# Gated layer with stick-breaking and sliding-window attention and output projection

A Trainium2 kernel in Tile, and a series of changes to it. Each change is traced through the code, then its result is given.

The sequence is handled in two halves of two 512-column groups, `halves = ([2, 3], [0, 1])`; normalised inputs and weights are split into a float32r high part and a low part, and `project` and `seven` accumulate three matmuls per k slice in PSUM. `window` and `stick` compute the two attentions, the gates are multiplied onto their outputs, and `finish` does the output projections and the last norm. Gate column tiles `pairs0` to 25 are taken two at a time: `pair_weights` builds the operands `t1`, `t3`, `t2` and `t4`, and `seven` forms the four output blocks from seven products, with `in_line` stepping the generators so that one pair's weights overlap the previous pair's products. Tile derives semaphores and slots from the accesses; PE follows code order throughout, and in the lines printed DVE follows it only inside the `manual_schedule` block of `in_line`.

## The inputs

The reference program's inputs, by name, type and shape:

~~~text
x: float32 [1, 2048, 1024]
meta_tokens: float32 [16, 1024]
norm_gain: float32 [1, 1024]
w_in: float32 [1, 1024, 6400]
w_branch_sb: float32 [1, 512, 1024]
w_branch_swa: float32 [1, 1024, 1024]
w_out: float32 [1, 1024, 1024]
attn_sinks: float32 [1, 16]
final_norm_gain: float32 [1024]
~~~

## The kernel

This version passes the check below. Parts that the changes do not touch are left out, as marked.

~~~python
from contextlib import ExitStack
import concourse.bass as bass
import concourse.tile as tile
from concourse import mybir
from concourse._compat import with_exitstack
F32 = mybir.dt.float32
F32R = mybir.dt.float32r
I32 = mybir.dt.int32
BF16 = mybir.dt.bfloat16
AF = mybir.ActivationFunctionType
ALU = mybir.AluOpType
AX = mybir.AxisListType
PSUM = bass.MemoryType.PSUM
DRAM = bass.MemoryType.DRAM
P = 128
D = 1024
KT = D // P
SEQ = 2048
NM = 16
GT = 512
RW = GT + NM
NB = SEQ // P
EPS = 1e-6
LT = 5
REST = ((11, 14), (16, 18))
PLAIN = 18
XS = 4
QB = 4
MID = 3
XP = (3, 7)
HS = True
SR = (1.05, 1.09)
ULAG = 3
AB = 6
QW = 6.0
C_SBQ, C_SBK, C_SBV, C_SWQ, C_SWK, C_SWV, C_SBZ, C_SWZ, C_GSB, C_GSW = (
    0, 512, 1024, 1536, 2560, 2688, 2816, 3328, 4352, 5376)
def f32(ap):
    return ap.bitcast(F32)
@with_exitstack
def tile_kernel(ctx, tc, x, xt, meta, metat, gain, w_in, w_sb, w_sw, w_out, sinks, fgain,
                cost, sint, ident_c, sel_c, out):
    nc = tc.nc
    V, A, G, T = nc.vector, nc.scalar, nc.gpsimd, nc.tensor
    def DMA(dst, src):
        nc.sync.dma_start(*(t.bitcast(F32) if t.dtype == F32R else t for t in (dst, src)))
    ctx.enter_context(tc.manual_schedule(engines={mybir.EngineType.PE}))
    cp = ctx.enter_context(tc.tile_pool(name="const", bufs=1, side="left"))
    dp = ctx.enter_context(tc.tile_pool(name="dram", bufs=1, space=DRAM))
    pp = ctx.enter_context(tc.tile_pool(name="ps", bufs=1, space=PSUM))
    def ps(tag):
        return pp.tile([P, 512], F32, tag=tag, name="ps_" + tag, bufs={"g": 2, "z": 2, "zm": 1, "t": 2, "o": 1}[tag])
    A.preload_act_table_set("natural_log_exp_and_others")
    ident = cp.tile([P, P], F32, name="ident")
    gn = cp.tile([P, KT], F32, name="gn")
    sel = cp.tile([P, 2, P], I32, name="sel")
    skb = cp.tile([P, 16], F32, name="skb")
    def late_consts():
        for i in range(2):
            DMA(sel[:, i, :], sel_c)
        DMA(skb, sinks.to_broadcast([P, 16]))
    vm = cp.tile([P, 4, P], F32R, name="vm")
    wm = [cp.tile([P, GT], F32R, name=f"wm{i}") for i in range(2)]
    vn = cp.tile([P, 4], F32, name="vn")
    vf = cp.tile([P, 16], F32, name="vf")
    mx = cp.tile([P, KT, 48], F32R, name="mx")
    mcs = cp.tile([P, 40], F32, name="mcs")
    for t in (vm, mx):
        V.memset(f32(t), 0.0)
    def dram(name, shape, dt=F32):
        return dp.tile(shape, dt, tag=name, name=name)
# ... lines 72 to 84 left out
    def split(h, l, src):
        if hsplit[0]:
            A.copy(h, src)
        else:
            G.tensor_scalar(h, src, 1.0, 1.0, op0=ALU.mult, op1=ALU.mult)
        (V if vsplit[0] else G).tensor_tensor(l, src, f32(h), op=ALU.subtract)
    def evac_split(h, l, acc, scale=1.0):
        A.activation(h, acc, AF.Copy, scale=scale)
        V.scalar_tensor_tensor(l, acc, scale, f32(h), op0=ALU.mult, op1=ALU.subtract)
    def rsqrt(r, ssq, pool, mid=lambda: None, t=None):
# ... lines 95 to 98 left out
        if t is None:
            t = pool.tile([P, 4], F32, tag="nwt", name="nwt", bufs=2)[:r.shape[0], :r.shape[1]]
# ... lines 101 to 105 left out
    def weave(main, side, ratio, credit=0.0):
        for c in main:
            clock[0] += c
            credit = min(credit + c * ratio, 6.0)
            while credit > 0:
                n = next(side, None)
                if n is None:
                    credit = float("-inf")
# ... lines 114 to 119 left out
    def chain(*gens):
        for g in gens:
            yield from g
    def drain(*gens):
        for _ in chain(*gens):
            pass
    wp = ctx.enter_context(tc.tile_pool(name="w", bufs=1, side="right"))
    kept = {}
    put_off, ready = [], {}
    def load(c0, w=w_in):
        raw = wp.tile([P, KT, P], F32, tag="raw", name="raw", bufs=2)[:, :w.shape[2], :]
        DMA(raw, w[c0 // P])
        return raw
    def weights(c0, w=w_in, raw=None, split=split):
# ... lines 134 to 136 left out
        wh, wl = (wp.tile([P, KT, P], F32R, tag=t, name=t, bufs=3)[:, :n, :] for t in ("wh", "wl"))
# ... lines 138 to 152 left out
    def rings():
        lp = cst.enter_context(tc.tile_pool(name="cl", bufs=1, side="left"))
        return lambda dt=F32R: lp.tile([P, GT], dt, tag="L", name="ringl", bufs=32)
# ... lines 156 to 172 left out
    def finish(ringl, osw, first):
        cp = cst.enter_context(tc.tile_pool(name="wb", bufs=1, side="right"))
        banks = iter(range(1 << 30))
        def bank():
            return ps("gzt"[next(banks) % 3])
        def ringr(n, dt=F32R):
            return cp.tile([P, GT], dt, tag=f"R{n}", name="ringr", bufs=16)
        def small(tag, bufs):
            return cp.tile([P, GT], F32, tag=tag, name=tag, bufs=bufs)
        fg = cp.tile([P, D], F32, name="fg")
        DMA(fg, fgain.to_broadcast([P, D]))
        small("gt", 3), ringr(0), ringr(1)
        cp.tile([P, 48], F32, name="padr")
        def project(acc, ws, ox):
            nk = len(ox)
            for k in range(nk):
                (wh, wl), (h, l) = ws, ox[k]
                T.matmul(acc, lhsT=wh[:, k, :], rhs=h, start=k == 0, stop=False)
                T.matmul(acc, lhsT=wh[:, k, :], rhs=l, start=False, stop=False)
                T.matmul(acc, lhsT=wl[:, k, :], rhs=h, start=False, stop=k == nk - 1)
        for half, groups in enumerate(halves):
            part, merged, wo = {}, {}, {}
            def out_weights(k, ch):
                raw = small("a", AB)
                DMA(raw, w_out[0, k * P:(k + 1) * P, ch * GT:(ch + 1) * GT])
                h, l = wo[k, ch] = ringr(ch), ringr(ch)
                A.copy(h, raw)
                V.tensor_tensor(l, raw, f32(h), op=ALU.subtract)
# ... lines 201 to 203 left out
            for d, g in order:
                if d == 4 and g == groups[0]:
                    osb = gated(*((zs, None) if half == 0 else (od, zs)), [(k, g) for g in groups for k in range(4)], lambda: ringr(1), lambda: small("a", AB))
                if d not in ws_of:
                    ws_of[d] = first if half == d == 0 else weights(d * P, w_sw)
                ws = ws_of[d]
                acc = bank()
# ... lines 211 to 228 left out
            for g in groups:
                for ts_ in ((0, 1, 2), (3,)) if g == groups[0] else ((0, 1), (2, 3)):
                    res, ssq = {}, {}
                    end = (half, g, ts_[-1]) == (1, groups[1], 3)
                    for ch in range(2):
                        cs = slice(ch * GT, (ch + 1) * GT)
                        for t in ts_:
                            row = g * GT + t * P
                            if ch == 0:
                                res[t] = cp.tile([P, D], F32, tag="xr", name="res", bufs=3)
                                DMA(res[t], x[row:row + P, :])
                            acc = bank()
                            ts = slice(t * P, (t + 1) * P)
# ... lines 242 to 248 left out
                            sq = cp.tile([P, GT], mybir.dt.bfloat16, tag="a", name="sq", bufs=AB)
                            if ch == 0:
                                ssq[t] = cp.tile([P, 2], F32, tag="ssq", name="ssq2", bufs=4)
# ... lines 252 to 255 left out
                            if end and t == 3:
                                V.tensor_tensor(r, r, fg[:, cs], op=ALU.mult)
                                if ch == 0:
                                    s0 = cp.tile([P, 1], F32, tag="rs", name="rs2", bufs=4)
                                    V.tensor_scalar(s0, ssq[t][:, 0:1], 1.0 / D, EPS, op0=ALU.mult, op1=ALU.add)
                    for t in ts_:
                        row = g * GT + t * P
                        if end and t == 3:
                            s1 = ssq[t][:, 1:2]
                            rs, u = (cp.tile([P, 1], F32, tag="rs", name="rs2", bufs=4) for _ in range(2))
# ... lines 266 to 272 left out
                            V.tensor_scalar(b, b, rs, u, op0=ALU.mult, op1=ALU.mult)
                            DMA(out[row:row + P, GT:], b)
                            A.activation(a, a, AF.Copy, scale=u)
                            DMA(out[row:row + P, :GT], a)
                            continue
                        V.tensor_tensor(ssq[t][:, 0:1], ssq[t][:, 0:1], ssq[t][:, 1:2], op=ALU.add)
                        rs = cp.tile([P, 1], F32, tag="rs", name="rs2", bufs=4)
                        rsqrt(rs, ssq[t][:, 0:1], cp)
                        for ch in range(2):
                            cs = slice(ch * GT, (ch + 1) * GT)
                            V.scalar_tensor_tensor(res[t][:, cs], res[t][:, cs], rs, fg[:, cs], op0=ALU.mult, op1=ALU.mult)
                        DMA(out[row:row + P, :], res[t])
                if half == 0:
                    g2 = halves[1][g - groups[0]]
# ... lines 287 to 289 left out
    xp = fst.enter_context(tc.tile_pool(name="x", bufs=1, side="right"))
    tp = fst.enter_context(tc.tile_pool(name="tmp", bufs=1, side="right"))
    xh, xl = {}, {}
    def tmp(dt=F32, rows=P):
        return tp.tile([rows, GT], dt, tag="tmp", name="tmp", bufs=7)
    def ring_x(dt=F32):
        return tp.tile([P, GT], dt, tag="xs", name="xs", bufs=XS)
    def sums():
        return tp.tile([P, 2, 4], F32, tag="ssq", name="ssq", bufs=3)
    def squares(src, rows, n):
        ssq = sums()
        for i in range(n):
            for f in range(2):
                t = ring_x()
                DMA(t[:rows], src[i * rows:(i + 1) * rows, f * GT:(f + 1) * GT])
                A.activation(t[:rows], t[:rows], AF.Square, accum_out=ssq[:rows, f, i:i + 1])
        return ssq
    def scales(ssq, rows, n, tag="rs", mid=lambda: None):
        V.tensor_tensor(ssq[:rows, 0, :n], ssq[:rows, 0, :n], ssq[:rows, 1, :n], op=ALU.add)
        rs = tp.tile([P, 4], F32, tag=tag, name="rs", bufs=2)
        rsqrt(rs[:rows, :n], ssq[:rows, 0, :n], tp, mid)
        return rs
    def spread(rs, rows, n):
        acc = ps("t")
        for i in range(n):
            T.transpose(acc[:, i * rows:(i + 1) * rows], rs[:rows, i:i + 1].to_broadcast([rows, P]), ident[:rows, :rows])
        return acc[:, :n * rows]
    def scale_rows(rs, rb=None):
        if rb is None:
            rb = tp.tile([P, GT], F32, tag="rb", name="rb", bufs=1)
        A.copy(rb, spread(rs, P, 4))
        return rb
    def x_tiles(key, n):
        xh[key] = xp.tile([P, KT, GT], F32R, tag=f"xh{n}", name="xh")
        xl[key] = xp.tile([P, KT, GT], F32R, tag=f"xl{n}", name="xl")
    def normal(g, k, t, rb):
        V.scalar_tensor_tensor(t, t, gn[:, k:k + 1], rb, op0=ALU.mult, op1=ALU.mult)
        A.copy(xh[g][:, k, :], t)
        yield
        V.tensor_tensor(xl[g][:, k, :], t, f32(xh[g][:, k, :]), op=ALU.subtract)
    def prep(g, rs, rb=None):
        x_tiles(g, g % 2)
        if rb is None:
            rb = scale_rows(rs)
        for k in range(KT):
            t = ring_x()
            DMA(t, xt[g, k])
            drain(normal(g, k, t, rb))
    def prep_meta(rs):
        t = ring_x()[:, :KT * NM].rearrange("p (k t) -> p k t", k=KT)
        DMA(t, metat.rearrange("(k p) t -> p k t", p=P))
        rows = spread(rs, NM, 1)
        V.tensor_tensor(t, t, gn.unsqueeze(2).to_broadcast([P, KT, NM]), op=ALU.mult)
        V.tensor_tensor(t, t, rows.unsqueeze(1).to_broadcast([P, KT, NM]), op=ALU.mult)
        yield
        A.copy(mx[:, :, 0:NM], t)
        V.tensor_tensor(mx[:, :, 32:], t, f32(mx[:, :, 0:NM]), op=ALU.subtract)
    def gemm(acc, w, g, pm=None):
        wh, wl = w
        for k in range(KT):
# ... lines 350 to 352 left out
            if k < KT - 1 or pm is not None:
                yield 0.65
        if pm is not None:
            gemm_meta(pm, w)
    def gemm_meta(pm, w):
        for k in range(KT):
            for t in w:
                T.matmul(pm[:48, :P], lhsT=mx[:, k, :], rhs=t[:, k, :], start=k == 0 and t is w[0],
                         stop=k == KT - 1 and t is w[1])
    def meta_sum(pm):
        t = tp.tile([NM, P], F32, tag="ms", name="ms", bufs=2)
        A.copy(t, pm[32:48, :P])
        V.tensor_tensor(t, pm[0:NM, :P], t, op=ALU.add)
        return t
    def meta_cols(ms, bank="zm"):
        tr = ps(bank)
        T.transpose(tr[:, :NM], ms, ident[:NM, :NM])
        return tr[:, :NM]
    def col_tile(w, g, use, first=False, bank="g", mbank="zm"):
        acc = ps(bank)
        pm = ps(mbank) if first else None
        yield from gemm(acc, w, g, pm)
        use(g, acc, None if pm is None else meta_sum(pm))
        yield 0.65
    spare = [False]
    held_ms = {}
    def load_held():
        for p in range(2):
            held_ms[p] = tp.tile([NM, P], F32, tag="msh", name="msh", bufs=2)
            DMA(held_ms[p], msd[p])
        pending.extend(held)
    def low(acc):
        return acc.bitcast(F32R) if spare[0] else tmp(F32R)
# ... lines 386 to 392 left out
                def later():
                    mc = meta_cols(held_ms[p] if p < 2 else ms, "t" if p < 2 else "zm")
                    h, l = tmp(F32R)[:, :NM], tmp(F32R)[:, :NM]
                    A.copy(h, mc)
                    V.tensor_tensor(l, mc, f32(h), op=ALU.subtract)
                    for i, t in enumerate((h, l)):
                        DMA(kd[p][3][i][:, GT:], t)
                pending.append(later)
        return weights(C_SBK + p * P), use, True
    def sb_q(p):
        def use(g, acc, ms):
            h, l = tmp(F32R), low(acc)
            evac_split(h, l, acc, 0.125)
            DMA(qd[p][g][0], h)
            DMA(qd[p][g][1], l)
        return weights(C_SBQ + p * P), use, False
    def to_rows(acc, hv, lv):
        t = tmp()
        A.copy(t, acc)
        def later():
            tr = ps("zm")
            for i in range(4):
                T.transpose(tr[:, i * P:(i + 1) * P], t[:, i * P:(i + 1) * P], ident)
            evac_split(hv, lv, tr.rearrange("p (b a d) -> p b a d", b=4, a=2))
        return later
    def meta_rows(ms, hv, lv):
        mv = ms.rearrange("p (a d) -> p a d", a=2)
        A.copy(hv, mv)
        V.tensor_tensor(lv, mv, f32(hv), op=ALU.subtract)
    pending, soon, late = [], [], []
    def flush(queue):
        todo = queue[:]
        del queue[:]
        for f in todo:
            f()
    def flush_all():
        while soon or late or pending:
            for queue in (soon, late, pending):
                flush(queue)
    def sb_v(p):
        def use(g, acc, ms):
# ... lines 434 to 438 left out
            def join(nxt):
                V.tensor_tensor(d[:, GT - 1:], nxt, t[:, GT - 1:], op=ALU.subtract)
                if g % 2 == 0:
                    A.copy(vn[:, p:p + 1], t[:, 0:1])
            def rows():
# ... lines 444 to 446 left out
                if g < 2:
                    vt = wp.tile([P, 4, 2, P], F32R, tag="raw", name="vt", bufs=2)
                else:
                    vt = tp.tile([P, 4, 2, P], F32R, tag="vt", name="vt", bufs=1)
# ... lines 451 to 472 left out
                def turned():
                    tr = ps("t")
                    T.transpose(tr[:32, :P], md, ident)
                    A.copy(vm[0:32, p], tr[:32, :P])
                    V.tensor_tensor(vm[64:96, p], tr[:32, :P], f32(vm[0:32, p]), op=ALU.subtract)
                    A.copy(vm[32:64, p], f32(vm[0:32, p]))
                    rows()
# ... lines 480 to 486 left out
    def gate(c0, dst, silu):
        def use(g, acc, ms):
            e = tmp()
            A.activation(e, acc, AF.Sigmoid)
            if silu:
                V.tensor_tensor(e, acc, e, op=ALU.mult)
            DMA(dst[g], e)
        return weights(c0), use, False
    def sums_of_x(bp, groups):
# ... lines 496 to 498 left out
        for t in ("s4h", "s4l"):
            bp.tile([P, KT // 2, P], F32R, tag=t, name=t, bufs=2)
        for n in ("t4", "t1", "t3", "t2"):
            q[n] = [bp.tile([P, KT // 2, GT], F32R, tag=n + e, name=n + e) for e in "hl"]
        def whole(n, k):
            t = tmp()
            V.tensor_tensor(t, f32(q[n][0][:, k, :]), f32(q[n][1][:, k, :]), op=ALU.add)
            return t
        def parted(n, k, t):
            h, l = (u[:, k, :] for u in q[n])
            A.copy(h, t)
            V.tensor_tensor(l, t, f32(h), op=ALU.subtract)
        ks = range(KT // 2)
        held = [], []
        for k in ks:
            b11, b12, b22 = (whole(n, k) for n in ("11", "12", "22"))
            t3, t1 = ring_x(), ps(("t", "t", "o", "zm")[k])
            V.tensor_tensor(t3, b22, b12, op=ALU.subtract)
            V.tensor_tensor(b22, t3, b11, op=ALU.add)
            parted("t2", k, b22)
            V.tensor_tensor(t1, b12, b11, op=ALU.subtract)
            held[0].append(t1)
            held[1].append(t3)
        yield q
        for n, ts in zip(("t1", "t3"), held):
            for k in ks:
                parted(n, k, ts[k])
        for k in ks:
            b21, (t2h, t2l) = whole("21", k), (f32(t[:, k, :]) for t in q["t2"])
            V.tensor_tensor(b21, b21, t2h, op=ALU.subtract)
            V.tensor_tensor(b21, b21, t2l, op=ALU.subtract)
            held[0].append(b21)
        yield q
        for k, t in zip(ks, held[0][KT // 2:]):
            parted("t4", k, t)
        yield q
    def pair_weights(bp, ca, cb, plain):
        t1, t3, t2 = ([wp.tile([P, KT, P], F32R, tag=t, name=t, bufs=3) for t in ("wh", "wl")] for _ in range(3))
        t4 = [bp.tile([P, KT // 2, P], F32R, tag=t, name=t, bufs=2) for t in ("s4h", "s4l")]
        lo, hi = slice(0, KT // 2), slice(KT // 2, KT)
        key = w_in.name, ca, cb
        if key in kept:
            yield
            for ts, ks in zip((t1, t3, t2, t4), kept[key]):
                for t, k in zip(ts, ks):
                    DMA(t, k)
        else:
            a, b = load(ca), load(cb)
            s = tp.tile([P, KT, P], F32, tag="vt", name="s", bufs=1)
            def parts(hl, t):
                A.copy(hl[0], t)
                V.tensor_tensor(hl[1], t, f32(hl[0]), op=ALU.subtract)
            parts(t1, a)
            V.tensor_tensor(s[:, hi], a[:, lo], b[:, lo], op=ALU.subtract)
            V.tensor_tensor(s[:, lo], b[:, hi], s[:, hi], op=ALU.subtract)
            parts(t3, s)
            yield
            V.tensor_tensor(a[:, lo], a[:, lo], s[:, lo], op=ALU.add)
            V.tensor_tensor(a[:, hi], a[:, hi], s[:, lo], op=ALU.subtract)
            parts(t2, a)
            parts(t4, b[:, hi])
            if plain:
                t5 = [ring_x(F32R).rearrange("p (k c) -> p k c", k=KT // 2) for _ in range(2)]
                parts(t5, b[:, lo])
                for c in (ca, cb):
                    kept[w_in.name, c] = [dram(f"{e}_{w_in.name}_{c}", [P, KT, P], F32R) for e in "hl"]
                for k, t in zip(kept[w_in.name, ca], t1):
                    DMA(k, t)
                for k, t, u in zip(kept[w_in.name, cb], t5, t4):
                    DMA(k[:, lo], t)
                    DMA(k[:, hi], u)
            else:
                kept[key] = []
                for n, ts in enumerate((t1, t3, t2, t4)):
                    kept[key].append([dram(f"p{n}{e}_{ca}", list(t.shape), F32R) for e, t in zip("hl", ts)])
                    for k, t in zip(kept[key][n], ts):
                        DMA(k, t)
        w = {"22": t4}
        for (n, n2), t in ((("11", "12"), t1), (("s2", "s3"), t3), (("s1", "s4"), t2)):
            w[n], w[n2] = ([u[:, c] for u in t] for c in (lo, hi))
        return w
    def seven(w, b, tag, use, lead, between):
        def product(acc, n, m, first, last):
            (wh, wl), (bh, bl) = w[n], b[m]
            for k in range(KT // 2):
                for i, (l, r) in enumerate(((wh, bh), (wh, bl), (wl, bh))):
                    T.matmul(acc, lhsT=l[:, k, :], rhs=r[:, k, :], start=first and k == i == 0,
                             stop=k == KT // 2 - 1 and i == 2, skip_group_check=not (first and last))
        a0, p1 = ps("g"), tmp()
        product(a0, "11", "11", True, lead)
        A.copy(p1, a0)
        if lead:
            a3 = ps(tag)
            product(a3, "12", "21", True, True)
            t = tmp()
            V.tensor_tensor(t, a3, p1, op=ALU.add)
        yield
        a1, a2 = ps("z"), ps("t")
        u2, u3 = tmp(), tmp()
        product(a1, "s2", "t2", True, False)
        V.tensor_tensor(u2, a1, p1, op=ALU.add)
        if lead:
            between()
            use(0, 0, t)
            yield
        else:
            product(a0, "12", "21", False, True)
            use(0, 0, a0)
        a3 = ps(tag)
        product(a2, "s1", "t1", True, False)
        product(a1, "s3", "t3", False, True)
        V.tensor_tensor(u3, a1, p1, op=ALU.add)
        product(a3, "22", "t4", True, True)
        V.tensor_tensor(p1, a2, u3, op=ALU.add)
        V.tensor_tensor(u3, a3, u3, op=ALU.add)
        use(1, 1, p1)
        use(1, 0, u3)
        yield
        product(a2, "s4", "22", False, True)
        V.tensor_tensor(u2, a2, u2, op=ALU.add)
        use(0, 1, u2)
    def gate_pair(bp, ga, gb, groups, q, tag, plain, lead, between):
        tiles = ga, gb
        def use(m, n, t):
            c0, dst, silu, src = tiles[m]
            e = tmp()
            A.activation(e, t, AF.Sigmoid)
            if silu:
                V.tensor_tensor(e, t, e, op=ALU.mult)
            o = ring_x()
            DMA(o, src[groups[n]])
            V.tensor_tensor(e, e, o, op=ALU.mult)
            DMA(dst[groups[n]], e)
        w = yield from pair_weights(bp, ga[0], gb[0], plain)
        yield
        yield from seven(w, q, tag, use, lead, between)
    def in_line(pairs):
        for n, g in enumerate(pairs):
            if n == 0:
                next(g)
                next(g)
                yield n
                with tc.manual_schedule(engines={mybir.EngineType.DVE}):
                    next(g)
                    next(g)
                    next(pairs[1])
                    next(g)
            else:
                next(g)
                if n + 1 < len(pairs):
                    next(pairs[n + 1])
            if n + 1 < len(pairs):
                next(pairs[n + 1])
                next(pairs[n + 1])
            drain(g)
            yield n
    def tiles_by_tile(makes, groups, meta=False):
        for mk in makes:
            w, use, wants = mk()
            for n, g in enumerate(reversed(groups) if wants == "back" else groups):
                yield from lagged(col_tile(w, g, use, meta and wants and n == 0))
    def by_group(ts, groups):
        for g in groups:
            for w, use, _ in ts:
                yield from lagged(col_tile(w, g, use))
    def lagged(gen):
        for n, c in enumerate(gen):
            yield c
            if n in (2, 4, 6):
                flush({2: soon, 4: late, 6: pending}[n])
    waiting = []
    def then(f):
        if hold[0]:
            waiting.append(f)
        else:
            f()
    hold = [False]
    def window(half, groups, sp):
        kk = sp.tile([P, 4, 9 * P], F32R, name="kk")
        vv = sp.tile([P, 9, 2, P], F32R, name="vv")
        ct = sp.tile([P, 2 * GT], F32, name="ct")
        sn = sp.tile([P, 2 * GT], F32, name="sn")
        DMA(ct, cost[:, groups[0] * GT:(groups[0] + 2) * GT])
        DMA(sn, sint[:, groups[0] * GT:(groups[0] + 2) * GT])
        sp.tile([P, 2, GT], F32R, tag="q", name="q", bufs=QB)
        for t in ("ph", "pl", "ch", "cl"):
            sp.tile([P, 4, P], F32R, tag=t, name=t, bufs=1)
        sp.tile([P, 2, GT], F32, tag="os", name="os", bufs=1)
# ... lines 687 to 695 left out
        def rope(acc, c, s, t, u, scale):
            for o in range(0, P, 64):
                A.activation(u[o:o + 32], acc[o + 32:o + 64], AF.Copy, scale=scale)
                A.activation(u[o + 32:o + 64], acc[o:o + 32], AF.Copy, scale=scale)
            V.scalar_tensor_tensor(t, acc, scale, c, op0=ALU.mult, op1=ALU.mult)
            V.tensor_tensor(u, u, s, op=ALU.mult)
            V.tensor_tensor(t, t, u, op=ALU.add)
# ... lines 703 to 711 left out
        def cols(n):
            return slice(n * GT, (n + 1) * GT)
# ... lines 714 to 720 left out
                    def later():
                        t, u = (tmp()[:, :NM] for _ in range(2))
                        rope(meta_cols(ms, "t"), cm, sm, t, u, 1.0)
                        put_k(t, 8 * P, NM)
# ... lines 725 to 727 left out
            def use(g, acc, ms):
                n = g - groups[0]
                rows = to_rows(acc, vv[:, 4 * n:4 * n + 4, :, 0:64], vv[:, 4 * n:4 * n + 4, :, 64:128])
                def later():
                    rows()
                    if ms is not None:
                        meta_rows(ms, vv[:NM, 8, :, 0:64], vv[:NM, 8, :, 64:128])
                    if half == 0 and n == 0:
                        DMA(ksv, kk[:, :, 0:P])
                        DMA(vsv, vv[:, 0].rearrange("p a d -> p (a d)"))
                pending.append(later)
            return weights(C_SWV), use, True
        qs = {}
        def sw_q(p):
            def use(g, acc, ms):
# ... lines 743 to 745 left out
                q = sp.tile([P, 2, GT], F32R, tag="q", name="q", bufs=QB)
                def put_q():
                    for a in range(2):
                        r = slice(64 * a, 64 * a + 64)
                        o = slice(64 - 64 * a, 128 - 64 * a)
                        A.copy(q[r, a, :], t[r])
                        V.tensor_tensor(q[o, a, :], t[r], f32(q[r, a, :]), op=ALU.subtract)
# ... lines 753 to 755 left out
        def scores(s, g, i, st):
            kv = s // 2
            blk = 4 * (g - groups[0]) + i
            sc = sp.tile([P, 4, P + 1], F32, tag="sc", name="sc", bufs=4)
# ... lines 760 to 774 left out
            nm, den = (sp.tile([P, 4], F32, tag=t, name=t, bufs=2) for t in ("nm", "den"))
# ... lines 776 to 782 left out
        def differences(b):
# ... lines 784 to 786 left out
            V.tensor_tensor(t, w[:, :, :, 0:64], w[:, :, :, 64:], op=ALU.add)
            d = ring_x(F32R).rearrange("p (b a d) -> p b a d", b=2, a=2)
            A.copy(d[:, :, :, 0:64], t)
            V.tensor_tensor(d[:, :, :, 64:], t, f32(d[:, :, :, 0:64]), op=ALU.subtract)
            dv.extend([d[:, 0], d[:, 1]])
        def turn(s, g, i, st):
# ... lines 793 to 795 left out
            ph, pl, ch, cl = (sp.tile([P, 4, P], F32R, tag=t, name=t, bufs=1) for t in ("ph", "pl", "ch", "cl"))
# ... lines 797 to 801 left out
        def values(s, g, i, st):
            kv = s // 2
            blk = 4 * (g - groups[0]) + i
            if i == 0:
                os_[0] = sp.tile([P, 2, GT], F32, tag="os", name="os", bufs=1)
# ... lines 807 to 823 left out
        def attend():
            units = [(s, g, i, {}) for s in range(4) for g in groups for i in range(4)]
            n = len(units)
            for u in range(n + ULAG):
                if u >= ULAG:
                    turn(*units[u - ULAG])
                yield 1.25
                if u < n:
                    last = 2 * units[u][0] + 1, units[u][1]
                    while last not in qs or (clock[0] < qs[last][1] and not ending):
                        yield 0
                    scores(*units[u])
                    if u < 4:
                        differences(2 * u)
                    yield 0.9
                if u >= ULAG:
                    values(*units[u - ULAG])
        return sw_k, sw_v, sw_q, attend, ending
    def stick(groups, bp, squared=()):
        kt, vc = {}, {}
        rows_of = {}
        mask, xq = [], []
        bp.tile([P, 4, P], F32R, tag="v", name="vc", bufs=5)
        for t, name, n in (("q1", "q1", 2), ("q2", "q2", 2), ("wh", "wth", 3), ("wl", "wtl", 3)):
            bp.tile([P, GT], F32R, tag=t, name=name, bufs=n)
# ... lines 849 to 855 left out
        def load_kv(h, g):
            p, a = divmod(h, 2)
            r = slice(64 * a, 64 * a + 64)
            if h not in kt:
                if h == 1:
                    bp.tile([P, 40], F32, name="pad")
                kt[h] = bp.tile([P, (4 - groups[0]) * GT + NM], F32R, tag=f"k{h % 2}", name="kt", bufs=1)
            for c in range(g, 4):
                if (h, c) in vc:
                    continue
                c0 = (c - groups[0]) * GT
                cs = slice(c0, c0 + GT + (NM if c == 3 else 0))
                DMA(kt[h][0:64, cs], kd[p][c][0][r])
                DMA(kt[h][64:128, cs], kd[p][c][1][r])
                v = vc[h, c] = bp.tile([P, 4, P], F32R, tag="v", name="vc", bufs=5)
                DMA(v, vd[p][c][a])
        def load_q(h, g):
            p, a = divmod(h, 2)
            r = slice(64 * a, 64 * a + 64)
            q1 = bp.tile([P, GT], F32R, tag="q1", name="q1", bufs=2)
            q2 = bp.tile([P, GT], F32R, tag="q2", name="q2", bufs=2)
            for t in range(2):
                DMA(q1[64 * t:64 * t + 64], qd[p][g][t][r])
                DMA(q2[64 * t:64 * t + 64], qd[p][g][1 - t][r])
            return q1, q2
        state = {}
        pairs = {}
        def pair(h, g):
            if (h // 2, g) not in pairs:
                pairs[h // 2, g] = ring_x()[:, :P].rearrange("p (j a m) -> p j a m", j=4, a=2), ring_x()
            return pairs[h // 2, g]
        def row_tile():
            return bp.tile([P, RW], F32, tag="row", name="row", bufs=15 if squared else 12)
        def row(h, g, n, j):
            if n == j == 0:
                state[h, g] = {"q": load_q(h, g), "last": {}}
                load_kv(h, g)
                n1 = len(state) - 1
                for t, acc in xq:
                    A.activation(t, t, AF.Square, accum_out=acc)
                del xq[:]
                if n1 > 5:
                    for src, acc in squared[2 * n1 - 12:2 * n1 - 10]:
                        t = row_tile()[:, :GT]
                        DMA(t, src)
                        xq.append((t, acc))
            st = state[h, g]
            last = st["last"]
            b0 = 4 * (g + n) + j
            nb = min(4, NB - b0)
            end = b0 + nb == NB
            w = nb * P + (NM if end and nb < 4 else 0)
            k0 = (b0 - 4 * groups[0]) * P
            own = end and nb == 4
            z = ps("z")
            zm = ps("zm") if own else None
            parts = [(z, 0, w // 2), (zm, w // 2, w + NM)] if own else [(z, 0, w)]
            w = parts[-1][2]
            for t, qt in enumerate(st["q"]):
                lq = qt[:, j * P:(j + 1) * P]
                for acc, a, b in parts:
                    T.matmul(acc[:, :b - a], lhsT=lq, rhs=kt[h][:, k0 + a:k0 + b], start=t == 0, stop=t == 1)
            r = row_tile()
            for acc, a, b in parts:
                A.activation(r[:, a:b], acc[:, :b - a], AF.Sigmoid, scale=-1.0)
            if not mask:
                mask.append(bp.tile([P, RW], BF16, name="mask"))
                G.memset(mask[0], 0.0)
                G.affine_select(out=mask[0][:, :P], in_=mask[0][:, :P], pattern=[[1, P]], compare_op=ALU.is_ge,
                                fill=1.0, base=-1, channel_multiplier=-1)
            if n == 0:
                V.tensor_tensor_scan(r[:, :w], r[:, :w], mask[0][:, :w], 1.0, op0=ALU.mult, op1=ALU.max)
            else:
                V.tensor_tensor_scan(r[:, :w], r[:, :w], r[:, :w], last[j], op0=ALU.mult, op1=ALU.min)
            last[j] = r[:, w - 1:w]
            rows_of[h, g, n, j] = r
            if end:
                G.tensor_copy(pair(h, g)[0][:, j, h % 2], r[:, w - NM:w])
        def turn(h, g, n, i):
            i = 3 - i if n == 0 else i
            nr = i + 1 if n == 0 else 4
            tr = ps("t")
            for j in range(nr):
                k0 = (i - j) % 4 * P
                T.transpose(tr[:, j * P:(j + 1) * P], rows_of[h, g, n - (j > i), j][:, k0:k0 + P], ident)
            m = nr * P
            wh = bp.tile([P, GT], F32R, tag="wh", name="wth", bufs=3)
            wl = bp.tile([P, GT], F32R, tag="wl", name="wtl", bufs=3)
            evac_split(wh[:, :m], wl[:, :m], tr[:, :m])
            av_todo.append((h, g, vc[h, g + n][:, i, :], wh[:, :m], wl[:, :m], n == 0 and i == 3, i == (0 if g == 3 else 3) and g + n == 3))
        def turn_meta(h, g):
            tr = ps("t")
            for j in range(4):
                T.transpose(tr[:32, j * P:(j + 1) * P], pair(h, g)[0][:, j].rearrange("p a m -> p (a m)"), ident)
            w = wm[g % 2]
            evac_split(w[0:32], w[32:64], tr[:32])
            A.copy(w[64:96], f32(w[0:32]))
            av_todo.append((h, g, vm[:, h // 2, :], w, None, False, False))
        def values():
            h, g, v, wh, wl, first, last = av_todo.pop(0)
            st = state[h, g]
            if first:
                st["o"] = ps("o")
            o = st["o"]
# ... lines 960 to 966 left out
            for r in (wh, wl):
                T.matmul(o[:, :n], lhsT=v, rhs=r, start=first and r is wh, stop=last and r is wl)
            if last:
                p, a = divmod(h, 2)
# ... lines 971 to 980 left out
        for s in range(n + LT + 3):
            if s < n:
                row(*steps[s])
                yield 0.45 if s > LT else 1.0
            t = s - LT
            if 0 <= t < n:
                if sum(steps[t][1:3]) == steps[t][3] == 3 and steps[t][0] % 2:
                    turn_meta(*steps[t][:2])
                    turned.append(s)
                    yield 0.43
                turn(*steps[t])
                turned.append(s)
                yield 0.43
            while av_todo and turned[0] < s - 1:
                del turned[0]
                yield values()
    sbt = [lambda p=p, f=f: f(p) for f, p in ((sb_k, 0), (sb_k, 1), (sb_q, 0), (sb_v, 0), (sb_v, 1), (sb_q, 1),
                                              (sb_k, 2), (sb_v, 2), (sb_q, 2), (sb_k, 3), (sb_v, 3), (sb_q, 3))]
    plain = ([(C_GSB + p * P, gs[p], False, None) for p in range(8)] + [(C_GSW + p * P, gw[p], False, None) for p in range(8)])
    silu = ([(C_SBZ + p * P, zs[p], True, od[p]) for p in range(4)] + [(C_SWZ + p * P, zw[p], True, ow[p]) for p in range(8)])
    gss = ([*plain[:14], *silu, *plain[14:]], [*plain[:12], *silu[:4], *plain[12:14], *silu[4:], *plain[14:]])
    gts_of = [[lambda s=s: gate(*s[:3]) for s in order] for order in gss]
    halves = ([2, 3], [0, 1])
# ... lines 1004 to 1006 left out
    with (tc.tile_pool(name="start", bufs=1, side="left") as bp,
# ... lines 1008 to 1010 left out
        def unscaled(g, k, t):
            DMA(t, xt[g, k])
            uh, ul = xh["u", g][:, k, :], xl["u", g][:, k, :]
            A.activation(uh, t, AF.Copy, scale=gn[:, k:k + 1])
            V.scalar_tensor_tensor(ul, t, gn[:, k:k + 1], f32(uh), op0=ALU.mult, op1=ALU.subtract)
        def wide(g, i):
            t = bp.tile([P, D], F32, tag="row0", name="row0", bufs=3)
            DMA(t, x[g * GT + i * P:g * GT + (i + 1) * P, :])
            return t
        def square(t, ssq, i, f=0):
            A.activation(t, t, AF.Square, accum_out=ssq[:, f, i:i + 1])
        def products(g, n, tag):
            accs[g, n] = ps(tag)
            drain(gemm(accs[g, n], ts[n][0], ("u", g)))
        def meta_product(n):
            pm = ps("zm")
            gemm_meta(pm, ts[n][0])
            ms[n] = meta_sum(pm)
        def scaled(g, n, rb):
            t = tmp()
            V.tensor_tensor(t, accs[g, n], rb, op=ALU.mult)
            return t
        def in_turns(*gens):
            live = list(gens)
            while live:
                live = [i for i in live if next(i, i) is not i]
        ssq0, ssq1 = sums(), sums()
        for t in (ssq0, ssq1):
            V.memset(t, 0.0)
        second = []
        def by_halves(wh, wl, raw):
            a, b = slice(0, KT // 2), slice(KT // 2, KT)
            A.copy(wh[:, a], raw[:, a])
            V.tensor_tensor(wl[:, a], raw[:, a], f32(wh[:, a]), op=ALU.subtract)
            def rest():
                A.copy(wh[:, b], raw[:, b])
                G.tensor_tensor(wl[:, b], raw[:, b], f32(wh[:, b]), op=ALU.subtract)
            second.append(rest)
# ... lines 1049 to 1053 left out
        for k in range(KT):
            raws.append(bp.tile([P, GT], F32, tag="raw0", name="raw0", bufs=KT))
# ... lines 1056 to 1064 left out
        metas = prep_meta(scales(ssm, NM, 1))
        next(metas)
        def blocks(g):
            r = slice(g * GT + 3 * P, (g + 1) * GT)
            ts = [(wide(g, i), i, 0) for i in range(3)] + [(ring_x(), 3, f) for f in range(2)]
            for t, i, f in ts[3:]:
                DMA(t, x[r, f * GT:(f + 1) * GT])
            return ts
# ... lines 1073 to 1077 left out
        xh["u", g1] = bp.tile([P, KT, GT], F32R, tag="uh", name="uh")
        xl["u", g1] = bp.tile([P, KT, GT], F32R, tag="ul", name="ul")
        for k in range(KT):
            unscaled(g1, k, bp.tile([P, GT], F32, tag="raw1", name="raw1", bufs=4) if k < 4 else tmp())
        rb0 = scale_rows(rs, bp.tile([P, GT], F32, tag="rb0", name="rb0"))
# ... lines 1083 to 1092 left out
        def last_weights(n):
            c = (C_SWK, C_SWV)[n]
            ready[c] = weights(c, raw=raw2[n])
# ... lines 1096 to 1114 left out
        for k in range(4):
            new.append(ring_x())
            DMA(new[k], xt[g1, k])
        raw = load(C_SWQ)
        pair = wp.tile([P, KT, P], F32, tag="raw", name="raw", bufs=2).rearrange("p k c -> p (k c)")
# ... lines 1120 to 1134 left out
        for k in range(0, KT, 2):
            in_turns(*(normal(g1, j, new[j], rb1) for j in (k, k + 1)))
            if k == 0:
                for j in (6, 7):
                    new.append(ring_x())
                    DMA(new[j], xt[g1, j])
                for j, t in put_off:
# ... lines 1142 to 1145 left out
    for half, groups in enumerate(halves):
        gts = gts_of[half]
        with tc.tile_pool(name=f"swa{half}", bufs=1, side="left") as sp:
# ... lines 1149 to 1153 left out
            if not m:
                prep(groups[1], rs)
                A.activation(tp.tile([P, 4], F32, tag="nwt", name="nwt", bufs=2)[:, :1], xl[groups[1]][:, 0, 0:1], AF.Exp, scale=0.0)
# ... lines 1157 to 1188 left out
        with tc.tile_pool(name=f"sb{half}", bufs=1, side="left") as bp:
# ... lines 1190 to 1200 left out
        with tc.tile_pool(name=f"pairs{half}", bufs=1, side="left") as bp:
            ts = [mk() for mk in gts[rest:pairs0]]
            sums_q = sums_of_x(bp, groups)
            tq = next(sums_q)
            for n, (w, use, _) in enumerate(ts):
                for i, g in enumerate(groups):
                    drain(lagged(col_tile(w, g, use, bank="gz"[i])))
            order = gss[half]
            todo = in_line([gate_pair(bp, order[n], order[n + 1], groups, tq, ("o", "zm")[n // 2 % 2],
                                      half == 0 and n < PLAIN, n == pairs0, lambda: next(sums_q)) for n in range(pairs0, 26, 2)])
            next(todo)
            next(sums_q)
            for n in todo:
                if half == 0 and n == 4:
# ... lines 1215 to 1217 left out
                    rs = tp.tile([P, 8], F32, tag="rs8", name="rs", bufs=1)
# ... lines 1219 to 1226 left out
        else:
# ... lines 1228 to 1239 left out
            osw.update(gated(zw, None, todo, ringl, tmp))
    first = weights(0, w_sw)
    fst.close()
    finish(ringl, osw, first)
    cst.close()
_OUT = (2048, 1024)
def kernel(**inputs):
    import numpy as np
    import concourse.bacc as bacc
    from concourse.bass_utils import run_bass_kernel_spmd
    a = {k: np.asarray(v) for k, v in inputs.items()}
    half = 32
# ... lines 1252 to 1256 left out
    def col_tiles(w):
        return w.reshape(w.shape[0] // P, P, w.shape[1] // P, P).transpose(2, 1, 0, 3)
    arrays = {
# ... lines 1260 to 1270 left out
        "cost": np.tile(np.cos(ang).astype(np.float32), (4, 1)),
        "sint": np.tile(np.concatenate([-sin, sin]), (2, 1)),
# ... lines 1273 to 1277 left out
    args = [nc.dram_tensor(f"in_{k}", v.shape, mybir.dt.from_np(v.dtype), kind="ExternalInput").ap()
            for k, v in arrays.items()]
    args.append(nc.dram_tensor("out_0", _OUT, F32, kind="ExternalOutput").ap())
# ... lines 1281 to 1285 left out
~~~

## The check

Each version is built for the chip and then run in the instruction-level simulator with its race detector on. The run must end, and the outputs must be finite and agree with the reference within bounds. A version can fail by a data race (a PSUM bank conflict among them), a semaphore race, a deadlock, NaN or inf, wrong values, a read of memory that it has not written, or a refusal by the build. The simulator fills memory that was never written with NaN and refuses most reads of bytes that still belong to an earlier tile. Tile gives a tile its slot at its first write; tiles of one tag take their slots in the order in which the code first writes them, while other ready work may be reordered; a deadlock over slots is found when the kernel is built.

## Change 1, to the kernel above

~~~diff
--- before.py
+++ after.py
@@ -532,13 +532,12 @@
         for k, t in zip(ks, held[0][KT // 2:]):
             parted("t4", k, t)
         yield q
-    def pair_weights(bp, ca, cb, plain):
+    def pair_weights(bp, ca, cb, plain, first):
         t1, t3, t2 = ([wp.tile([P, KT, P], F32R, tag=t, name=t, bufs=3) for t in ("wh", "wl")] for _ in range(3))
         t4 = [bp.tile([P, KT // 2, P], F32R, tag=t, name=t, bufs=2) for t in ("s4h", "s4l")]
         lo, hi = slice(0, KT // 2), slice(KT // 2, KT)
         key = w_in.name, ca, cb
         if key in kept:
-            yield
             for ts, ks in zip((t1, t3, t2, t4), kept[key]):
                 for t, k in zip(ts, ks):
                     DMA(t, k)
@@ -552,13 +551,12 @@
             V.tensor_tensor(s[:, hi], a[:, lo], b[:, lo], op=ALU.subtract)
             V.tensor_tensor(s[:, lo], b[:, hi], s[:, hi], op=ALU.subtract)
             parts(t3, s)
-            yield
             V.tensor_tensor(a[:, lo], a[:, lo], s[:, lo], op=ALU.add)
             V.tensor_tensor(a[:, hi], a[:, hi], s[:, lo], op=ALU.subtract)
             parts(t2, a)
             parts(t4, b[:, hi])
             if plain:
-                t5 = [ring_x(F32R).rearrange("p (k c) -> p k c", k=KT // 2) for _ in range(2)]
+                t5 = [(ring_x if first else tmp)(F32R).rearrange("p (k c) -> p k c", k=KT // 2) for _ in range(2)]
                 parts(t5, b[:, lo])
                 for c in (ca, cb):
                     kept[w_in.name, c] = [dram(f"{e}_{w_in.name}_{c}", [P, KT, P], F32R) for e in "hl"]
@@ -629,13 +627,12 @@
             DMA(o, src[groups[n]])
             V.tensor_tensor(e, e, o, op=ALU.mult)
             DMA(dst[groups[n]], e)
-        w = yield from pair_weights(bp, ga[0], gb[0], plain)
+        w = pair_weights(bp, ga[0], gb[0], plain, lead)
         yield
         yield from seven(w, q, tag, use, lead, between)
     def in_line(pairs):
         for n, g in enumerate(pairs):
             if n == 0:
-                next(g)
                 next(g)
                 yield n
                 with tc.manual_schedule(engines={mybir.EngineType.DVE}):
@@ -648,7 +645,6 @@
                 if n + 1 < len(pairs):
                     next(pairs[n + 1])
             if n + 1 < len(pairs):
-                next(pairs[n + 1])
                 next(pairs[n + 1])
             drain(g)
             yield n
~~~

`pair_weights` becomes a plain function that splits each pair in one step, `in_line` drops matching `next` calls, and `t5` uses `tmp` after the first pair. Two things are to be checked: whether every `wl` slot the second pair writes inside `manual_schedule` is freed without a DVE instruction ordered behind that write, and whether `tmp`'s seven slots serve `t5` alongside `p1`, `u2` and `u3`.

With the inner `yield` gone, `next(pairs[1])` inside the DVE-ordered block issues the second pair's `parts(t1, a)`, `parts(t3, s)` and `parts(t2, a)`, all ahead of the following `next(g)`. Tags `wh` and `wl` have `bufs=3`, all held by the first pair. Its `t1` is last read by "12"; its `t3` by "s3", which, of the block's DVE work, needs only the earlier read of `a1` into `u2`.

Its `t2` is last read by `product(a2, "s4", "22", False, True)`. That adds into `a2`, so it waits for `V.tensor_tensor(p1, a2, u3, op=ALU.add)`, issued by the following `next(g)`. DVE places this add behind the second pair's `t2` subtract into `hl[1]`. The subtract reads `hl[0]`, written by `A.copy(hl[0], t)`, which needs the slot "s4" must free. Copy waits for "s4", "s4" for the add, the add for the subtract, the subtract for the copy.

For `tmp`, `p1`, `t`, `u2`, one `e`, two `t5` tiles and `u3` make seven of `bufs=7`, `between` having released the `b21` tiles. The circle closes regardless.

Verdict: it deadlocks.

Result: the version deadlocked.

~~~text
DeadlockException: Deadlock detected!
Tile raw_7770 (needed by I-7771, InstDMACopy from kernel.py::46) is waiting for a slot of tag 'raw' (without tag= or offset=, a tile's tag is its name) of pool 'w' (bufs=2); all of that tag's slots are held by raw_7551, raw_7553.
Tile xs_7751 (needed by I-7752, InstDMACopy from kernel.py::46) is waiting for a slot of tag 'xs' (without tag= or offset=, a tile's tag is its name) of pool 'tmp' (bufs=4); all of that tag's slots are held by xs_7625, xs_7632, xs_7668, xs_7704.
Tile wh_7547 (needed by I-7564, InstTensorCopy from kernel.py::548) is waiting for a slot of tag 'wh' (without tag= or offset=, a tile's tag is its name) of pool 'w' (bufs=3); all of that tag's slots are held by wh_7412, wh_7543, wh_7545.
[cut]
~~~

## Change 2, to the kernel above

~~~diff
--- before.py
+++ after.py
@@ -538,7 +538,6 @@
         lo, hi = slice(0, KT // 2), slice(KT // 2, KT)
         key = w_in.name, ca, cb
         if key in kept:
-            yield
             for ts, ks in zip((t1, t3, t2, t4), kept[key]):
                 for t, k in zip(ts, ks):
                     DMA(t, k)
@@ -552,7 +551,6 @@
             V.tensor_tensor(s[:, hi], a[:, lo], b[:, lo], op=ALU.subtract)
             V.tensor_tensor(s[:, lo], b[:, hi], s[:, hi], op=ALU.subtract)
             parts(t3, s)
-            yield
             V.tensor_tensor(a[:, lo], a[:, lo], s[:, lo], op=ALU.add)
             V.tensor_tensor(a[:, hi], a[:, hi], s[:, lo], op=ALU.subtract)
             parts(t2, a)
@@ -629,13 +627,12 @@
             DMA(o, src[groups[n]])
             V.tensor_tensor(e, e, o, op=ALU.mult)
             DMA(dst[groups[n]], e)
-        w = yield from pair_weights(bp, ga[0], gb[0], plain)
+        w = pair_weights(bp, ga[0], gb[0], plain)
         yield
         yield from seven(w, q, tag, use, lead, between)
     def in_line(pairs):
         for n, g in enumerate(pairs):
             if n == 0:
-                next(g)
                 next(g)
                 yield n
                 with tc.manual_schedule(engines={mybir.EngineType.DVE}):
@@ -648,7 +645,6 @@
                 if n + 1 < len(pairs):
                     next(pairs[n + 1])
             if n + 1 < len(pairs):
-                next(pairs[n + 1])
                 next(pairs[n + 1])
             drain(g)
             yield n
@@ -884,19 +880,17 @@
             if (h // 2, g) not in pairs:
                 pairs[h // 2, g] = ring_x()[:, :P].rearrange("p (j a m) -> p j a m", j=4, a=2), ring_x()
             return pairs[h // 2, g]
-        def row_tile():
-            return bp.tile([P, RW], F32, tag="row", name="row", bufs=15 if squared else 12)
         def row(h, g, n, j):
             if n == j == 0:
+                load_kv(h, g)
                 state[h, g] = {"q": load_q(h, g), "last": {}}
-                load_kv(h, g)
                 n1 = len(state) - 1
                 for t, acc in xq:
                     A.activation(t, t, AF.Square, accum_out=acc)
                 del xq[:]
                 if n1 > 5:
                     for src, acc in squared[2 * n1 - 12:2 * n1 - 10]:
-                        t = row_tile()[:, :GT]
+                        t = bp.tile([P, GT], F32, tag="xq", name="xq", bufs=4)
                         DMA(t, src)
                         xq.append((t, acc))
             st = state[h, g]
@@ -915,7 +909,7 @@
                 lq = qt[:, j * P:(j + 1) * P]
                 for acc, a, b in parts:
                     T.matmul(acc[:, :b - a], lhsT=lq, rhs=kt[h][:, k0 + a:k0 + b], start=t == 0, stop=t == 1)
-            r = row_tile()
+            r = bp.tile([P, RW], F32, tag="row", name="row", bufs=12)
             for acc, a, b in parts:
                 A.activation(r[:, a:b], acc[:, :b - a], AF.Sigmoid, scale=-1.0)
             if not mask:
~~~

`pair_weights` becomes one step with fewer `next` calls, `load_kv` precedes `load_q`, and squared inputs move from `row` to a four-slot `xq`. Two things are to be checked: whether twelve `row` and four `xq` slots suffice and fit in SBUF, and whether every `wl` slot the second pair writes inside `manual_schedule` is freed without a DVE instruction ordered behind that write.

Without `squared`, `row` already ran on 12 slots; the three extra ones served the squares. Each call that fills `xq` first squares the tiles, at most two, already in it, so four slots cover them. Twelve rows and four `xq` tiles take 12 × 2,112 + 4 × 2,048 = 33,536 bytes per partition against 31,680. The squares serve the later half, so they run with `groups` `[2, 3]`, where the two `kt` tiles are together 8,192 bytes smaller than with `[0, 1]`. That place holds.

In `in_line`, `next(pairs[1])` now runs all of `pair_weights` in the DVE-ordered block, ahead of the first pair's third stage. The second pair's `t1` and `t3` take two of three `wh` slots, freed by "12" and "s3"; the first pair's `t2` keeps the last until `product(a2, "s4", "22", False, True)`. That product waits for `V.tensor_tensor(p1, a2, u3, op=ALU.add)` to read `a2`. On DVE this add follows the second pair's `t2` subtract, which needs `A.copy(hl[0], t)`, which needs the slot. The circle is closed.

Verdict: it deadlocks.

Result: the version deadlocked.

~~~text
DeadlockException: Deadlock detected!
Tile raw_7770 (needed by I-7771, InstDMACopy from kernel.py::46) is waiting for a slot of tag 'raw' (without tag= or offset=, a tile's tag is its name) of pool 'w' (bufs=2); all of that tag's slots are held by raw_7551, raw_7553.
Tile wh_7547 (needed by I-7564, InstTensorCopy from kernel.py::548) is waiting for a slot of tag 'wh' (without tag= or offset=, a tile's tag is its name) of pool 'w' (bufs=3); all of that tag's slots are held by wh_7412, wh_7543, wh_7545.
If the tiles on a line above must be live at the same time, raise bufs= for their tag or give some of them another tag.
  line 1275, in kernel: with tile.TileContext(nc, schedule_with_timeline_sim=True) as tc:
~~~

## Change 3, to the kernel above

~~~diff
--- before.py
+++ after.py
@@ -649,7 +649,6 @@
                     next(pairs[n + 1])
             if n + 1 < len(pairs):
                 next(pairs[n + 1])
-                next(pairs[n + 1])
             drain(g)
             yield n
     def tiles_by_tile(makes, groups, meta=False):
@@ -884,19 +883,17 @@
             if (h // 2, g) not in pairs:
                 pairs[h // 2, g] = ring_x()[:, :P].rearrange("p (j a m) -> p j a m", j=4, a=2), ring_x()
             return pairs[h // 2, g]
-        def row_tile():
-            return bp.tile([P, RW], F32, tag="row", name="row", bufs=15 if squared else 12)
         def row(h, g, n, j):
             if n == j == 0:
+                load_kv(h, g)
                 state[h, g] = {"q": load_q(h, g), "last": {}}
-                load_kv(h, g)
                 n1 = len(state) - 1
                 for t, acc in xq:
                     A.activation(t, t, AF.Square, accum_out=acc)
                 del xq[:]
                 if n1 > 5:
                     for src, acc in squared[2 * n1 - 12:2 * n1 - 10]:
-                        t = row_tile()[:, :GT]
+                        t = bp.tile([P, GT], F32, tag="xq", name="xq", bufs=4)
                         DMA(t, src)
                         xq.append((t, acc))
             st = state[h, g]
@@ -915,7 +912,7 @@
                 lq = qt[:, j * P:(j + 1) * P]
                 for acc, a, b in parts:
                     T.matmul(acc[:, :b - a], lhsT=lq, rhs=kt[h][:, k0 + a:k0 + b], start=t == 0, stop=t == 1)
-            r = row_tile()
+            r = bp.tile([P, RW], F32, tag="row", name="row", bufs=12)
             for acc, a, b in parts:
                 A.activation(r[:, a:b], acc[:, :b - a], AF.Sigmoid, scale=-1.0)
             if not mask:
~~~

`in_line` advances the next pair one step less before `drain(g)`, `load_kv` precedes `load_q`, and squared inputs move from `row` to a four-slot `xq`. Two things are to be checked: whether the next pair's `wh` and `wl` tiles can wait for the current pair's later `seven` products without blocking them, and whether twelve `row` and four `xq` slots suffice and fit in SBUF.

For `n` of 1 and more, `next(g)` now stops after "11", and both `next(pairs[n + 1])` calls put the next pair's `t1`, `t3` and `t2` in front of `g`'s other products. The three slots come free after "12", "s3" and "s4". Those need `p1` copied from `a0`, `u2` read from `a1` and `p1` read from `a2`, none of which touches the next pair's tiles. Only PE is in code order there, so ACT and DVE run this ready work meanwhile. The `t5` tiles, ahead of `o` in tag `xs`, are split from `b` alone. In the DVE block the second pair splits at most `t1` and `t3`; "s3" needs `u2`, which stands earlier, and `t2` is split after the block.

Without `squared`, `row` already had 12 slots. `xq` is squared before two more tiles are loaded, so four suffice. The squares serve the later half, so they run with `groups` `[2, 3]`, whose two `kt` tiles are together 16,512 − 8,320 = 8,192 bytes smaller: exactly four `xq` tiles. Over these tags the pool equals the unsquared half's.

Verdict: it passes the check.

Result: the version passed the check.

## Change 4, on top of change 3

~~~diff
--- before.py
+++ after.py
@@ -635,7 +635,6 @@
     def in_line(pairs):
         for n, g in enumerate(pairs):
             if n == 0:
-                next(g)
                 next(g)
                 yield n
                 with tc.manual_schedule(engines={mybir.EngineType.DVE}):
~~~

`in_line` advances the first pair once instead of twice before its first yield, so each of its steps inside `manual_schedule` falls one stage earlier. Two things are to be checked: whether the second pair's `t3` split gets its `wl` slot without needing the DVE read of `a1` into `u2` ordered behind it, and whether `between` still fills `q["t4"]` before the "22" product.

`pair_weights` yields after `parts(t3, s)`, and `gate_pair` yields again once the weights are done, so the first pair enters the DVE-ordered block with only `t1` and `t3` written. Inside, the first `next(g)` writes `t2` and `t4`, the second runs "11" and "12", `next(pairs[1])` splits the second pair's `t1` and `t3`, and the last `next(g)` issues `V.tensor_tensor(u2, a1, p1, op=ALU.add)`.

The second pair's `t1` gets the `wh` slot freed after "12"; the first pair's `t3` and `t2` hold the other two of `bufs=3`. The second pair's `t3` therefore waits for `product(a1, "s3", "t3", False, True)`. That adds into `a1`, so it waits for `u2` to be read from it. DVE holds `u2` behind the `t3` subtract into `wl`, and the subtract reads what `A.copy(hl[0], t)` writes into the slot still awaited. Copy, "s3", `u2`, subtract, copy: the circle closes.

`between()` still precedes `product(a3, "22", "t4", True, True)` in the code, so `q["t4"]` is in order, but that stage cannot be reached.

Verdict: it deadlocks.

Result: the version deadlocked.

~~~text
DeadlockException: Deadlock detected!
Tile wh_7513 (needed by I-7528, InstTensorCopy from kernel.py::549) is waiting for a slot of tag 'wh' (without tag= or offset=, a tile's tag is its name) of pool 'w' (bufs=3); all of that tag's slots are held by wh_7410, wh_7412, wh_7511.
Tile raw_7682 (needed by I-7683, InstDMACopy from kernel.py::46) is waiting for a slot of tag 'raw' (without tag= or offset=, a tile's tag is its name) of pool 'w' (bufs=2); all of that tag's slots are held by raw_7519, raw_7680.
Tile xs_7745 (needed by I-7746, InstDMACopy from kernel.py::46) is waiting for a slot of tag 'xs' (without tag= or offset=, a tile's tag is its name) of pool 'tmp' (bufs=4); all of that tag's slots are held by xs_7558, xs_7626, xs_7633, xs_7653.
[cut]
~~~

## Change 5, on top of change 3

~~~diff
--- before.py
+++ after.py
@@ -636,7 +636,6 @@
         for n, g in enumerate(pairs):
             if n == 0:
                 next(g)
-                next(g)
                 yield n
                 with tc.manual_schedule(engines={mybir.EngineType.DVE}):
                     next(g)
@@ -648,6 +647,7 @@
                 if n + 1 < len(pairs):
                     next(pairs[n + 1])
             if n + 1 < len(pairs):
+                next(pairs[n + 1])
                 next(pairs[n + 1])
             drain(g)
             yield n
~~~

`in_line` advances the first pair once less before its first yield and each following pair once more before `drain(g)`. Two things are to be checked: whether the second pair's "11" product can precede the first pair's third stage on PE, and whether its `t3` split gets a `wl` slot without needing the DVE read of `a1` into `u2` ordered behind it.

The second pair's "11" reads only its own `t1` and `q["11"]`. Its `t1` takes the slots free after the first pair's `product(a3, "12", "21", True, True)`, and its `a0` is one of two `g` banks, the first pair's being finished once copied to `p1`. On PE it may thus stand before `product(a2, "s1", "t1", True, False)`; this place holds.

One `next(g)` before `yield n` leaves the first pair at the end of `parts(t3, s)`. The DVE-ordered block then runs `t2` and `t4`, next "11" and "12", next the second pair's `t1` and `t3` splits, and last the stage with `V.tensor_tensor(u2, a1, p1, op=ALU.add)`. At the second pair's `t3`, the three `wh` slots hold its `t1` and the first pair's `t3` and `t2`. The first pair's `t3` is freed by `product(a1, "s3", "t3", False, True)`, which adds into `a1` and waits for `u2`. `u2` is behind the `t3` subtract on DVE; the subtract needs `A.copy(hl[0], t)`; the copy needs that slot. Nothing in this ring can start.

Verdict: it deadlocks.

Result: the version deadlocked.

~~~text
DeadlockException: Deadlock detected!
Tile wh_7513 (needed by I-7528, InstTensorCopy from kernel.py::549) is waiting for a slot of tag 'wh' (without tag= or offset=, a tile's tag is its name) of pool 'w' (bufs=3); all of that tag's slots are held by wh_7410, wh_7412, wh_7511.
Tile raw_7772 (needed by I-7773, InstDMACopy from kernel.py::46) is waiting for a slot of tag 'raw' (without tag= or offset=, a tile's tag is its name) of pool 'w' (bufs=2); all of that tag's slots are held by raw_7519, raw_7770.
Tile xs_7704 (needed by I-7705, InstDMACopy from kernel.py::46) is waiting for a slot of tag 'xs' (without tag= or offset=, a tile's tag is its name) of pool 'tmp' (bufs=4); all of that tag's slots are held by xs_7558, xs_7641, xs_7648, xs_7668.
[cut]
~~~
